# A change to a kernel

A Trainium2 kernel in raw Bass. Each change is traced through the code before it is run; then its result is given, and at the end why.

## The inputs

From the reference program:

~~~python
D_MODEL = 1024
BATCH = 1
SEQ = 512
DEPTH = 1
DEC_BATCH = 8
DEC_SEQ = 4
PAST_LEN = 2048
PAGE_SIZE = 128
HEAD_DIM = 64
ATTN_WIDTH = D_MODEL // 2
N_HEADS = ATTN_WIDTH // HEAD_DIM
CONV_WIDTH = D_MODEL - ATTN_WIDTH
CONV_K = 3
MIX_WIDTH = ATTN_WIDTH + CONV_WIDTH
IN_COLS = 3 * ATTN_WIDTH + 3 * CONV_WIDTH
BRANCHES = ((128, 1), (512, 4), (2048, 16))
W_MAX = 2048
Q_BLOCK = 128
ROPE_THETA = 10000.0
N_EXPERTS = 64
TOP_K = 8
N_GROUPS = 8
TOPK_GROUPS = 4
D_EXPERT = D_MODEL // 4
D_SHARED = D_EXPERT
ROUTED_SCALE = 2.5
MOE_BLOCK = 128
EPS = 1e-6
kernel_name = 'hymba_dilated_conv_moe_step'
_drawn_inputs = setup_inputs
def setup_inputs(seed: int = 0) -> dict:
    key = jax.random.key(seed)
    ks = jax.random.split(key, 24)
    def nrm(k, shape, scale):
        return jax.random.normal(k, shape, jnp.float32) * scale
    d = D_MODEL
    buf = min(W_MAX, PAST_LEN)
    return {
        'x_prompt': nrm(ks[0], (BATCH, SEQ, d), 1.0),
        'x_sample': nrm(ks[1], (DEC_BATCH, DEC_SEQ, d), 1.0),
        'c_prompt': nrm(ks[2], (BATCH, d), 1.0),
        'c_sample': nrm(ks[3], (DEC_BATCH, d), 1.0),
        'cache_k': nrm(ks[4], (DEPTH, DEC_BATCH, buf, N_HEADS, HEAD_DIM), 1.0),
        'cache_v': nrm(ks[5], (DEPTH, DEC_BATCH, buf, N_HEADS, HEAD_DIM), 1.0),
        'state_conv': nrm(ks[6], (DEPTH, DEC_BATCH, CONV_K - 1, CONV_WIDTH), 1.0),
        'w_ada': nrm(ks[7], (DEPTH, d, 6 * d), 0.5 * d ** -0.5),
        'b_ada': nrm(ks[8], (DEPTH, 6 * d), 0.02),
        'w_in': nrm(ks[9], (DEPTH, d, IN_COLS), d ** -0.5),
        'conv_w': nrm(ks[10], (DEPTH, CONV_K, CONV_WIDTH), CONV_K ** -0.5),
        'g_attn_out': 1.0 + nrm(ks[11], (DEPTH, ATTN_WIDTH), 0.02),
        'g_conv_out': 1.0 + nrm(ks[12], (DEPTH, CONV_WIDTH), 0.02),
        'w_out': nrm(ks[13], (DEPTH, MIX_WIDTH, d), MIX_WIDTH ** -0.5),
        'w_router': nrm(ks[14], (DEPTH, d, N_EXPERTS), d ** -0.5),
        'router_bias': nrm(ks[15], (DEPTH, N_EXPERTS), 0.01),
        'w_exp_gate': nrm(ks[16], (DEPTH, N_EXPERTS, d, D_EXPERT), d ** -0.5),
        'w_exp_up': nrm(ks[17], (DEPTH, N_EXPERTS, d, D_EXPERT), d ** -0.5),
        'w_exp_down': nrm(ks[18], (DEPTH, N_EXPERTS, D_EXPERT, d), D_EXPERT ** -0.5),
        'w_sh_gate': nrm(ks[19], (DEPTH, d, D_SHARED), d ** -0.5),
        'w_sh_up': nrm(ks[20], (DEPTH, d, D_SHARED), d ** -0.5),
        'w_sh_down': nrm(ks[21], (DEPTH, D_SHARED, d), D_SHARED ** -0.5),
        'g_final': 1.0 + nrm(ks[22], (d,), 0.02),
    }
def setup_inputs(seed=0):
    import zlib
    import numpy as np
    out = dict(_drawn_inputs(seed))
    spreads = {}
    factors = {'g_attn_out': 3.823, 'g_conv_out': 4.006, 'g_final': 2.812}
    for name, (base, spread) in spreads.items():
        noise = np.random.default_rng([zlib.crc32(name.encode()), seed]).standard_normal(out[name].shape)
        drawn = base * np.exp(spread * noise) if base else spread * noise
        out[name] = jnp.asarray(drawn.astype(out[name].dtype))
    for name, factor in factors.items():
        out[name] = (out[name] * factor).astype(out[name].dtype)
    return out
~~~

## The kernel

This version passes the check below. Parts that the changes do not touch are left out, as marked.

~~~python
import numpy as np
from contextlib import ExitStack
import concourse.bass as bass
from concourse import mybir
F32 = mybir.dt.float32
BF16 = mybir.dt.bfloat16
I32 = mybir.dt.int32
U32 = mybir.dt.uint32
ALU = mybir.AluOpType
ACT = mybir.ActivationFunctionType
AX = mybir.AxisListType
P = 128
D = 1024
KC = D // P
SEQ, DEC_B, DEC_T = 512, 8, 4
NS = DEC_B * DEC_T
NTOK = SEQ + NS
NPT = SEQ // P
NT = NPT + 1
HEADS, HD = 8, 64
W = HEADS * HD
WC = W // P
PAST, WIN = 2048, 512
WIN0 = PAST - WIN
SPARSE = WIN0 // 16
SK = WIN + 4 * SPARSE + NS
NE, TOPK, NGRP, GSZ = 64, 8, 8, 8
FE = 256
EPS = 1e-6
NADA, NIN = 12, 6
MAXB = (NTOK * TOPK + NE * (P - 1)) // P
TRIPS = -(-MAXB // 3)
OUTSIDE = 8192
BRANCHES = ((128, 1), (512, 4), (2048, 16))
C_ID, C_IOTA, C_BASE, C_TRI, C_ONE = 0, 128, 256, 384, 512
C_LOW, C_VALID, C_IP, C_TRIP, C_LP = 640, 704, 709, 710, 743
C_POW = C_LP + NT * 5
C_END = C_POW + 1
A_PM, A_PN = 0, 512
A_SM = 1024
A_SN = A_SM + 2 * SK
A_BD = A_SN + 2 * SK
A_SEL = A_BD + W
A_END = A_SEL + 2 * NS
def rows(t):
    return P if t < NPT else NS
def branch_count(dist):
    n = np.zeros(dist.shape, np.float32)
    for w, d in BRANCHES:
        n += (dist >= 0) & (dist <= w) & (dist % d == 0)
    return n
# ... lines 52 to 98 left out
def layer(nc, io):
    ctx = ExitStack()
    def sem(name):
        return ctx.enter_context(nc.semaphore(name))
    def keep(name, shape, dt=F32):
        return ctx.enter_context(nc.sbuf_tensor("sb_" + name, shape, dt))
    psum = ctx.enter_context(nc.psum_tensor("psum", [P, 8, 512], F32))
    mod_rows = nc.dram_tensor("mod_rows", (1 + DEC_B, 6 * D), F32, kind="Internal").ap()
    h_rows = nc.dram_tensor("h_rows", (NTOK, D), F32, kind="Internal").ap()
    expert_rows = nc.dram_tensor("expert_rows", (NTOK * TOPK, D), F32, kind="Internal").ap()
# ... lines 109 to 117 left out
    def store(eng, dst, src):
        n_stores[0] += 1
        return eng.dma_start(dst, src).then_inc(stored, 16)
    def bc_row(ap_row, n):
        return ap_row.broadcast_to([n, ap_row.shape[1]])
    def mod_sample(j):
        return mod_rows[1:1 + DEC_B, j * D:(j + 1) * D].unsqueeze(1).broadcast_to([DEC_B, DEC_T, D])
    def stage_1():
        st = ExitStack()
        def tmp(name, shape, dt=F32):
            return st.enter_context(nc.sbuf_tensor("sb_" + name, shape, dt))
# ... lines 129 to 167 left out
        with nc.Block() as block:
            @block.sync
            def _(sp):
                for n in range(NADA + NIN):
                    if n >= 4:
                        if n - 4 < NADA:
                            sp.wait_ge(w_used, n - 3)
                        else:
                            sp.wait_ge(proj, NT * (n - 3 - NADA))
                    src = (io["w_ada"][0][:, n * 512:(n + 1) * 512] if n < NADA else
                           io["w_in"][0][:, order[n - NADA] * W:(order[n - NADA] + 1) * W])
                    sp.dma_start(ring[:, n % 4], src.rearrange("(k p) n -> p k n", p=P)).then_inc(w_in[n % 4], 16)
                sp.wait_ge(qk_ok, 2 * NT)
                sp.wait_ge(v_ok, NT)
                for name, src in (("k", k_sb), ("v", v_sb)):
                    store(sp, io[name + "_prompt"].rearrange("a b (t p) h d -> p (a b t) (h d)", p=P), src[:, 0:NPT, :])
                    store(sp, io[name + "_sample"].rearrange("a b t h d -> (a b t) (h d)"), src[0:NS, NPT, :])
                sp.wait_ge(tail_sb, 1)
                store(sp, io["conv_prompt"].rearrange("a b t n -> (a b t) n"), tail_rows[0:2, :])
                store(sp, io["conv_sample"].rearrange("a b t n -> (a b t) n"), tail_rows[2:, :])
            @block.gpsimd
            def _(pool):
                pool.memset(v_sb[:, NPT, :], 0.0).then_inc(pads, 1)
                pool.memset(up[:, :, 0:2], 0.0).then_inc(pads, 1)
                pool.dma_start(rope[:, :, :, :], io["rope"].rearrange("p (a t n) -> p a t n", a=2, t=NT)).then_inc(small_in, 16)
                pool.dma_start(state[:, :], io["state_conv"].rearrange("a b t n -> (a b t) n")).then_inc(small_in, 16)
                for j in range(3):
                    pool.dma_start(convw[:, j, :], io["conv_w"][0, j].rearrange("(c p) -> p c", p=P),
                                   allow_slow_non_contiguous=True).then_inc(small_in, 16)
                for j, g in enumerate(("g_attn_out", "g_conv_out")):
                    pool.dma_start(gains[:, j, :], io[g][0].rearrange("(c p) -> p c", p=P),
                                   allow_slow_non_contiguous=True).then_inc(small_in, 16)
                for ready, dst, src in ((ms_ok, ss[:, 0], ss[:, 1]), (cms_ok, conv_r, cs)):
                    pool.wait_ge(ready, 1)
                    for r, a, b in ((P, 0, NPT), (NS, NPT, NT)):
                        pool.tensor_tensor(dst[0:r, a:b], src[0:r, a:b], cst[0:r, C_POW:C_POW + 1].broadcast_to([r, b - a]), ALU.pow).then_inc(rs_ok, 1)
                pool.wait_ge(rs_ok, 4)
            @block.scalar
            def _(act):
                act.dma_start(c_sb[0:1, 0, :], io["c_prompt"]).then_inc(c_in, 16)
                act.dma_start(c_sb[1:, 0, :], io["c_sample"]).then_inc(c_in, 16)
                act.dma_start(cst[:, :], io["cst"]).then_inc(cst_in, 16)
                act.dma_start(xh[:, 0:NPT, :], io["x_prompt"][0].rearrange("(t p) n -> p t n", p=P)).then_inc(x_in, 16)
                act.dma_start(xh[0:NS, NPT, :], io["x_sample"].rearrange("b t n -> (b t) n")).then_inc(x_in, 16)
                act.dma_start(mod, bc_row(io["b_ada"], 1 + DEC_B)).then_inc(bias_in, 16)
                act.wait_ge(c_in, 32)
                act.activation(c_sb[:, 1, :], c_sb[:, 0, :], ACT.Exp, scale=-1.0).then_inc(c_exp, 1)
                for n in range(NADA):
                    act.wait_ge(mod_ok, n + 1)
                    act.dma_start(mod_rows[:, n * 512:(n + 1) * 512], mod[:, n * 512:(n + 1) * 512]).then_inc(mod_out, 16)
                    if n == 3:
                        act.wait_ge(mod_out, 64)
                        for j, dst in ((0, bc_shift), (1, bc_scale)):
                            act.dma_start(dst[:, 0, :], bc_row(mod_rows[0:1, j * D:(j + 1) * D], P)).then_inc(bc_in, 16)
                            act.dma_start(dst[0:NS, 1, :], mod_sample(j)).then_inc(bc_in, 16)
                for t in range(NT):
                    act.wait_ge(hT_ps, 2 * t + 1)
                    act.copy(hT[:, 0:4, t * P:t * P + rows(t)],
                             psum[:, 3 + (2 * t) % 4, :].rearrange("p (k n) -> p k n", k=4)[:, :, 0:rows(t)]).then_inc(hT_a, 1)
                act.wait_ge(pads, 1)
                for t in range(NT):
                    act.wait_ge(proj, 2 * NT + t + 1)
                    act.copy(v_sb[0:rows(t), t, :], psum[0:rows(t), (2 * NT + t) % 3, :]).then_inc(v_ok, 1)
                for m in range(WC):
                    act.wait_ge(cmm, m + 1)
                    act.copy(hcT[:, m, 0:SEQ], psum[:, 3 + m % 2, :])
                    act.copy(hcT[:, m, SEQ:], psum[:, 5 + m % 2, 0:NS]).then_inc(hc_ok, 1)
                act.wait_ge(small_in, 7 * 16)
                for m in range(WC):
                    act.wait_ge(gcb_ok, WC + m + 1)
                    act.activation(hcT[:, m, :], convT[:, m, :], ACT.Square).then_inc(sq_ok, 1)
                    act.activation(convg[:, m, :], convT[:, m, :], ACT.Copy, scale=gains[:, 1, m:m + 1]).then_inc(sq_ok, 1)
                act.wait_ge(mod_out, NADA * 16)
            @block.vector
            def _(v):
                n_step = [0]
                def step(ins):
                    n_step[0] += 1
                    ins.then_inc(v_step, 1)
                def settle():
                    v.wait_ge(v_step, n_step[0])
# ... lines 249 to 265 left out
                settle()
                v.sem_inc(ms_ok, 1)
                v.wait_ge(bias_in, 16)
                for n in range(NADA):
# ... lines 270 to 292 left out
                for j, dst in ((0, q_sb), (1, k_sb)):
                    for t in range(NT):
# ... lines 295 to 309 left out
                        settle()
                        v.sem_inc(qk_ok, 1)
                v.wait_ge(pads, 2)
                v.wait_ge(st_ok, 1)
                for m in range(WC):
# ... lines 315 to 321 left out
                    settle()
                    v.sem_inc(gcb_ok, 1)
                    cp = convT[:, m, 0:SEQ]
                    cq = convT[:, m, SEQ:].rearrange("p (b t) -> p b t", b=DEC_B)
                    for j in range(3):
                        wj = convw[:, j, m:m + 1]
                        if j == 0:
                            step(v.tensor_scalar(cp, up[:, m, 0:SEQ], wj, None, ALU.mult))
                            step(v.tensor_scalar(cq, uss[:, :, 0:DEC_T], wj, None, ALU.mult))
                        else:
                            settle()
                            step(v.scalar_tensor_tensor(cp, up[:, m, j:j + SEQ], wj, cp, ALU.mult, ALU.add))
# ... lines 334 to 336 left out
                settle()
                v.sem_inc(tail_ok, 1)
                for m in range(WC):
                    v.wait_ge(cmm, 2 * WC + m + 1)
# ... lines 341 to 343 left out
                    settle()
                    v.sem_inc(gcb_ok, 1)
                v.wait_ge(tail_ps, 1)
                v.tensor_copy(tail_rows[:, :], psum[0:18, 0, :]).then_inc(tail_sb, 1)
# ... lines 348 to 350 left out
                settle()
                v.sem_inc(cms_ok, 1)
            @block.tensor
            def _(pe):
# ... lines 355 to 385 left out
                for j in range(3):
                    n = NADA + j
                    pe.wait_ge(w_in[n % 4], 16 * (n // 4 + 1))
                    for t in range(NT):
# ... lines 390 to 393 left out
                        if i >= 3:
                            if i - 3 < 2 * NT:
                                pe.wait_ge(qk_ok, i - 2)
                            else:
                                pe.wait_ge(v_ok, i - 2 - 2 * NT)
                        for k in range(KC):
# ... lines 400 to 402 left out
                for j in range(3):
                    n = NADA + 3 + j
                    pe.wait_ge(w_in[n % 4], 16 * (n // 4 + 1))
                    for m in range(WC):
                        i = j * WC + m
                        if i >= 2:
                            if i - 2 < WC:
                                pe.wait_ge(hc_ok, i - 1)
                            else:
                                pe.wait_ge(gcb_ok, i - 1 - WC)
                        for k in range(KC):
# ... lines 414 to 431 left out
    def load_expert(eng, dst, gate, up_, down, signal):
        gu = dst[:, 0:KC * 2 * FE].rearrange("p (k n) -> p k n", k=KC)
        eng.dma_start(gu[:, :, 0:FE], gate.rearrange("(k p) n -> p k n", p=P)).then_inc(signal, 16)
        eng.dma_start(gu[:, :, FE:], up_.rearrange("(k p) n -> p k n", p=P)).then_inc(signal, 16)
        eng.dma_start(dst[:, KC * 2 * FE:].rearrange("p (k n) -> p k n", k=2),
                      down.rearrange("(k p) n -> p k n", p=P)).then_inc(signal, 16)
    def stage_2():
        st = ExitStack()
        def tmp(name, shape, dt=F32):
            return st.enter_context(nc.sbuf_tensor("sb_" + name, shape, dt))
# ... lines 442 to 475 left out
        def load_cache(eng, dst, cache, b, signal):
            c = cache[0, b].rearrange("r h d -> r (h d)")
            eng.dma_start(dst[:, 0:4, :], c[WIN0:, :].rearrange("(p t) n -> p t n", t=4)).then_inc(signal, 16)
            eng.dma_start(dst[0:SPARSE, 4:8, :],
                          c[0:WIN0, :].rearrange("(j s) n -> j s n", s=16)[:, 0:4, :]).then_inc(signal, 16)
        with nc.Block() as block:
            @block.sync
            def _(sp):
                sp.dma_start(masks[:, :], io["masks"]).then_inc(masks_in, 16)
                def key(b):
                    if b >= 2:
                        sp.wait_ge(ssc, 4 * (b - 1))
                    load_cache(sp, kring[:, b % 2], io["cache_k"], b, k_in[b % 2])
                def value(b):
                    if b >= 4:
                        sp.wait_ge(spv, b - 3)
                    load_cache(sp, vring[:, b % 4], io["cache_v"], b, v_in[b % 4])
                for b in range(4):
                    if b == 1:
                        sp.wait_ge(stored, 6 * 16)
                    key(b)
                    value(b)
                for b in (4, 6):
                    key(b)
                    key(b + 1)
                    value(b)
                    value(b + 1)
                sp.wait_ge(ssc, 4 * DEC_B)
                sp.dma_start(wout, io["w_out"][0].rearrange("(k p) n -> p k n", p=P)).then_inc(wout_in, 16)
                sp.wait_ge(spv, 6)
                load_expert(sp, shared, io["w_sh_gate"][0], io["w_sh_up"][0], io["w_sh_down"][0], shared_in)
            @block.gpsimd
            def _(pool):
                pool.memset(qz[:, :, :, :], 0.0).then_inc(zeroed, 1)
                pool.memset(spT[:, 8, :], 0.0).then_inc(zeroed, 1)
            @block.scalar
            def _(act):
                for i in range(2 * WC):
                    act.wait_ge(turn_ps, i + 1)
                    act.copy((qT, kT)[i % 2][:, i // 2, :], psum[:, 4 + i % 2, :]).then_inc(turn_ok, 1)
                N = NPT * HEADS
                for n in range(N + 2):
                    if n < N:
                        act.wait_ge(sc_read, n + 1)
                        w = (n // HEADS + 1) * P
                        act.activation(probs[:, n % 3, 0:w], probs[:, n % 3, 0:w], ACT.Exp,
                                       bias=nmax[:, n:n + 1], scale=-1.0).then_inc(exp_ok, 1)
                    m = n - 2
                    if m >= 0:
                        act.wait_ge(pT_ps, m + 1)
                        if m >= 2:
                            act.wait_ge(pv, m - 1)
                        w = (m // HEADS + 1) * P
                        act.copy(pT[:, m % 2, 0:w], psum[:, 4 + m % 2, 0:w]).then_inc(pT_ok, 1)
                for g in range(2):
                    for e in range(16 * g, 16 * g + 16):
                        act.wait_ge(kt_ps, e + 1)
                        if e >= 2:
                            act.wait_ge(ssc, e - 1)
                        act.copy(KTs[:, e % 2, 0:WIN], psum[:, e % 2, :]).then_inc(kt_a, 1)
                    act.wait_ge(ssc_read, g + 1)
                    act.activation(sp_[:, :], sp_[:, :], ACT.Exp, bias=snm[:, g, 2:3], scale=-1.0).then_inc(sexp, 1)
                    act.wait_ge(spt_ps, g + 1)
                    act.copy(spT[:, 0:4, :], psum[:, 0, :].rearrange("p (t n) -> p t n", t=4)).then_inc(spt_a, 1)
            @block.vector
            def _(v):
                n_step = [0]
                def step(ins):
                    n_step[0] += 1
                    ins.then_inc(v_step, 1)
                def settle():
                    v.wait_ge(v_step, n_step[0])
# ... lines 548 to 554 left out
                settle()
                v.sem_inc(new_ok, 1)
                v.wait_ge(masks_in, 16)
                N = NPT * HEADS
                def finish_tile(i):
                    v.wait_ge(pv, HEADS * (i + 1))
                    step(v.reciprocal(rden[:, i * HEADS:(i + 1) * HEADS], den[:, i * HEADS:(i + 1) * HEADS]))
                    settle()
                    v.tensor_tensor(attn[:, i, :].rearrange("p (h d) -> p h d", h=HEADS),
                                    psum[:, 6 + i % 2, :].rearrange("p (h d) -> p h d", h=HEADS),
                                    rden[:, i * HEADS:(i + 1) * HEADS].unsqueeze(2).broadcast_to([P, HEADS, HD]),
                                    ALU.mult).then_inc(pv_read, 1)
# ... lines 567 to 618 left out
            def _(pe):
# ... lines 620 to 632 left out
                N = NPT * HEADS
# ... lines 634 to 675 left out
                for g in range(2):
# ... lines 677 to 703 left out
                    for b in range(4 * g, 4 * g + 4):
                        lo = 32 * (b % 4)
                        pe.wait_ge(v_in[b % 4], 32 * (b // 4 + 1))
                        for t in range(9):
                            k = P if t < 4 or t == 8 else SPARSE
                            rhs = vring[0:k, b % 4, t, :] if t < 8 else v_sb[:, NPT, :]
                            last = pe.matmul(psum[lo:lo + 32, 6 + g, :], spT[0:k, t, lo:lo + 32], rhs,
                                             start=(t == 0), stop=(t == 8))
# ... lines 712 to 718 left out
    def stage_3():
        st = ExitStack()
        def tmp(name, shape, dt=F32):
            return st.enter_context(nc.sbuf_tensor("sb_" + name, shape, dt))
# ... lines 723 to 753 left out
        erun = [cf[:, 960 + 96 * n:960 + 96 * (n + 1)] for n in range(2)]
        nblk, cnt, first = (cf[:, 1152 + 64 * n:1152 + 64 * (n + 1)] for n in range(3))
        grp = cf[:, 1344:1384].rearrange("p (t g) -> p t g", t=NT)
        gok = cf[:, 1384:1424].rearrange("p (t g) -> p t g", t=NT)
        gneg = cf[:, 1424:1464].rearrange("p (t g) -> p t g", t=NT)
        top = cf[:, 1464:1504].rearrange("p (t g) -> p t g", t=NT)
        gsum, grec = cf[:, 1504:1509], cf[:, 1509:1514]
        blkf, tripf = cf[:, 1514:1515], cf[:, 1515:1516]
        maskb = cf[:, 1520:1520 + 160].bitcast(BF16).rearrange("p (t e) -> p t e", t=NT)
        trib = cf[:, 1680:1680 + 64].bitcast(BF16)
        oneb = cf[:, 1744:1744 + 64].bitcast(BF16)
        DN0 = 2 * NT
        names = ("x_in bc_in small_in ams rs an_ok aT_ps aT_ok prod_c prod_a tc_ok x2_ok ms h2_ok h2_ps h2_a h2_v logit "
                 "ex_ok zeroed mask_ok cnt_ps blk_ok tab_ps tab_ok table_ok consts_ok "
                 "sgu ssil shid sht shT  "
                 "list_mm list_ok oh_ok idx_ok xt_ps xt_a xt_v gu sil_ok hid_ok ht_ps ht_ok dn out_a out_v pick_ok go").split()
        s = {n: sem("s3_" + n) for n in names}
        h_out = [sem(f"s3_h_out{i}") for i in range(2)]
        w_in = [sem(f"s3_w{i}") for i in range(3)]
        gath = [sem(f"s3_gath{i}") for i in range(3)]
        scat = [sem(f"s3_scat{i}") for i in range(3)]
        v_step = sem("s3_v_step")
        def trips(eng):
            eng.wait_ge(s["tab_ok"], 1)
            return eng.value_load(tab[0:1, P:P + 1], min_val=0, max_val=TRIPS)
        def expert_of(eng, b):
            return eng.value_load(tab[0:1, bass.ds(b, 1)], min_val=0, max_val=NE - 1)
        def who(v, b, u):
            e = expert_of(v, b)
            v.tensor_tensor(blk[:, u, :].unsqueeze(2), gpos[:, :, bass.ds(e, 1)],
                            cst[:, bass.ds(b + C_BASE, 1)].unsqueeze(1).broadcast_to([P, NT, 1]), ALU.subtract).then_inc(s["blk_ok"], 1)
            v.tensor_copy(pick[:, u, :, :].unsqueeze(2), table[:, :, bass.ds(e, 1), :]).then_inc(s["pick_ok"], 1)
            v.wait_ge(s["blk_ok"], b + 1)
            for t in range(NT):
                last = v.tensor_scalar(oh[:, u, t, :], cst[:, C_IOTA:C_IOTA + P], blk[:, u, t:t + 1], None, ALU.is_equal)
            last.then_inc(s["oh_ok"], 1)
        def fill_list(pe, b, u):
            pe.wait_ge(s["oh_ok"], b + 1)
            pe.wait_ge(s["pick_ok"], b + 1)
            pe.wait_ge(s["list_ok"], b)
            for t in range(NT):
                last = pe.matmul(psum[:, 6, 0:9], oh[:, u, t, :], pick[:, u, t, :], start=(t == 0), stop=(t == NT - 1))
            last.then_inc(s["list_mm"], 1)
        def read_list(v, b, u):
            v.wait_ge(s["list_mm"], b + 1)
            v.tensor_reduce(got[:, u, :], psum[:, 6, 0:9].rearrange("p (a c) -> p a c", a=3), AX.X, ALU.add).then_inc(s["list_ok"], 1)
            v.wait_ge(s["list_ok"], b + 1)
            v.tensor_scalar(idx[:, u, 0:1], got[:, u, 0:1], float(OUTSIDE), None, ALU.add).then_inc(s["idx_ok"], 1)
            v.tensor_scalar(idx[:, u, 1:2], got[:, u, 1:2], float(TOPK * OUTSIDE), None, ALU.add).then_inc(s["idx_ok"], 1)
        def gather(pool, b, u, last_row):
            pool.wait_ge(s["idx_ok"], 2 * b + 2)
            pool.sem_inc(s["go"], 1)
            pool.indirect_dma_start(xg[:, u, :], None, h_rows, bass.IndirectOffsetOnAxis(ap=idx[:, u, 0:1], axis=0),
                                    bounds_check=last_row, oob_is_err=False).then_inc(gath[u], 16)
        def turn_rows(pe, b, u, arrived):
            pe.wait_ge(gath[u], arrived)
            for k in range(KC):
                last = pe.transpose(psum[:, 1 + k // 4, (k % 4) * P:(k % 4 + 1) * P], xg[:, u, k * P:(k + 1) * P], ident)
                if k % 4 == 3:
                    last.then_inc(s["xt_ps"], 1)
        def take_rows_a(act, b, u):
            act.wait_ge(s["xt_ps"], 2 * b + 1)
            act.copy(xT[:, u, 0:4, :], psum[:, 1, :].rearrange("p (k n) -> p k n", k=4)).then_inc(s["xt_a"], 1)
        def take_rows_v(v, b, u):
            v.wait_ge(s["xt_ps"], 2 * b + 2)
            v.tensor_copy(xT[:, u, 4:8, :], psum[:, 2, :].rearrange("p (k n) -> p k n", k=4)).then_inc(s["xt_v"], 1)
        def gate_up(pe, bank, r, lhs, w, done):
            gu = w[:, 0:KC * 2 * FE].rearrange("p (k n) -> p k n", k=KC)
            for k in range(KC):
                last = pe.matmul(psum[0:r, bank, :], lhs(k), gu[:, k, :], start=(k == 0), stop=(k == KC - 1))
            last.then_inc(done, 1)
        def down(pe, r, w, done, waits):
            dn = w[:, KC * 2 * FE:].rearrange("p (k n) -> p k n", k=2)
            for n in range(2):
                waits(n)
                for k in range(2):
                    last = pe.matmul(psum[0:r, 4 + n, :], hidT[:, k, 0:r], dn[:, k, n * 512:(n + 1) * 512],
                                     start=(k == 0), stop=(k == 1))
                last.then_inc(done, 1)
        def turn_hidden(pe, r, done):
            for k in range(2):
                last = pe.transpose(psum[:, 3, k * P:k * P + r], hid[0:r, k * P:(k + 1) * P], ident[0:r, 0:r])
            last.then_inc(done, 1)
        with nc.Block() as block:
            @block.sync
            def _(sp):
                sp.dma_start(x2[:, 0:NPT, :], io["x_prompt"][0].rearrange("(t p) n -> p t n", p=P)).then_inc(s["x_in"], 16)
                sp.dma_start(x2[0:NS, NPT, :], io["x_sample"].rearrange("b t n -> (b t) n")).then_inc(s["x_in"], 16)
                for n, j in enumerate((2, 3, 4)):
                    sp.dma_start(bc[:, n, 0, :], bc_row(mod_rows[0:1, j * D:(j + 1) * D], P)).then_inc(s["bc_in"], 16)
                    sp.dma_start(bc[0:NS, n, 1, :], mod_sample(j)).then_inc(s["bc_in"], 16)
                sp.dma_start(wr[:, :, :], io["w_router"][0].rearrange("(k p) n -> p k n", p=P)).then_inc(s["small_in"], 16)
                sp.dma_start(bias[:, :], bc_row(io["router_bias"], P)).then_inc(s["small_in"], 16)
                for t in range(NT):
                    sp.wait_ge(s["h2_ok"], t + 1)
                    sp.dma_start(h_rows[t * P:t * P + rows(t), :], work[0:rows(t), 1 + t % 2, :]).then_inc(h_out[t % 2], 16)
                nb = trips(sp)
                with sp.Fori(0, TRIPS) as i:
                    with sp.If(nb > i):
                        for u in range(3):
                            b = 3 * i + u
                            e = expert_of(sp, b)
                            sp.wait_ge(s["dn"], 2 * (b - 2) + DN0)
                            load_expert(sp, wslot[(u + 1) % 3],
                                        io["w_exp_gate"][0, bass.ds(e, 1)].rearrange("a d f -> (a d) f"),
                                        io["w_exp_up"][0, bass.ds(e, 1)].rearrange("a d f -> (a d) f"),
                                        io["w_exp_down"][0, bass.ds(e, 1)].rearrange("a d f -> (a d) f"), w_in[u])
            @block.gpsimd
            def _(pool):
                pool.memset(table[:, :, :, :].rearrange("p t e c -> p (t e c)"), 0.0).then_inc(s["zeroed"], 1)
                pool.wait_ge(s["zeroed"], 1)
                for t in range(NT):
                    pool.tensor_copy(table[:, t, :, 0:5],
                                     cst[:, C_LP + 5 * t:C_LP + 5 * t + 5].unsqueeze(1).broadcast_to([P, NE, 5])).then_inc(s["consts_ok"], 1)
                minus_half = cst[:, C_POW:C_POW + 1]
                def inverse_root(dst, src):
                    n = dst.shape[1]
                    pool.tensor_tensor(dst, src, minus_half[0:dst.shape[0]].broadcast_to([dst.shape[0], n]), ALU.pow).then_inc(s["rs"], 1)
                pool.wait_ge(s["ams"], 1)
                inverse_root(ss[:, 1, 0:NPT], ss[:, 0, 0:NPT])
                inverse_root(ss[0:NS, 1, NPT:], ss[0:NS, 0, NPT:])
                for t in range(NT):
                    pool.wait_ge(s["ms"], t + 1)
                    inverse_root(ss[0:rows(t), 3, t:t + 1], ss[0:rows(t), 2, t:t + 1])
                pool.wait_ge(s["h2_ps"], 2 * NT)
                pool.wait_ge(s["prod_a"], NT)
                pool.memset(cf[:, 0:1152], 0.0).then_inc(s["zeroed"], 1)
                pool.memset(scores, 1.0).then_inc(s["zeroed"], 1)
                for n in range(2):
                    pool.wait_ge(h_out[n], 16 * (3 - n))
                pool.memset(xg[:, :, :], 0.0).then_inc(s["zeroed"], 1)
                last_row, last_expert_row = pool.to_reg(NTOK - 1), pool.to_reg(NTOK * TOPK - 1)
                pool.wait_ge(s["zeroed"], 4)
                gather(pool, 0, 0, last_row)
                gather(pool, 1, 1, last_row)
                nb = trips(pool)
                with pool.Fori(0, TRIPS) as i:
                    with pool.If(nb > i):
                        for u in range(3):
                            b = 3 * i + u
                            pool.wait_ge(s["xt_ps"], 2 * b)
                            gather(pool, b + 2, (u + 2) % 3, last_row)
                            pool.wait_ge(s["out_a"], b + 1 + NT)
                            pool.wait_ge(s["out_v"], b + 1 + NT)
                            pool.sem_inc(s["go"], 1)
                            pool.indirect_dma_start(expert_rows, bass.IndirectOffsetOnAxis(ap=idx[:, u, 1:2], axis=0),
                                                    out[:, u, :], None, bounds_check=last_expert_row,
                                                    oob_is_err=False).then_inc(scat[u], 16)
                each, ahead = pool.snap(16 * nb), pool.snap(16 * nb + 16)
                for u in range(3):
                    pool.wait_ge(scat[u], each)
                for u in range(2):
                    pool.wait_ge(gath[u], ahead)
                pool.wait_ge(gath[2], each)
                pool.wait_ge(s["go"], 6 * nb + 2)
            @block.scalar
            def _(act):
                act.wait_ge(s["rs"], 2)
                for t in range(NT):
                    r = rows(t)
                    act.activation(attn[0:r, t, :], attn[0:r, t, :], ACT.Copy, scale=ss[0:r, 1, t:t + 1]).then_inc(s["an_ok"], 1)
                def take_attn(t):
                    act.wait_ge(s["aT_ps"], t + 1)
                    for c in range(WC):
                        last = act.activation(aT[:, t % 2, c, 0:rows(t)], psum[:, 0, c * P:c * P + rows(t)], ACT.Copy,
                                              scale=gains[:, 0, c:c + 1])
                    last.then_inc(s["aT_ok"], 1)
                def take_norm(t):
                    act.wait_ge(s["h2_ps"], 2 * t + 1)
                    act.copy(h2T[:, 0:4, t * P:t * P + rows(t)],
                             psum[:, 6, :].rearrange("p (k n) -> p k n", k=4)[:, :, 0:rows(t)]).then_inc(s["h2_a"], 1)
                for t in range(NT):
                    r = rows(t)
                    take_attn(t)
                    act.wait_ge(s["prod_c"], t + 1)
                    if t:
                        act.wait_ge(s["x2_ok"], t)
                    act.activation(work[0:r, 0, :], psum[0:r, 4:6, :].rearrange("p a n -> p (a n)"), ACT.Copy,
                                   scale=conv_r[0:r, t:t + 1]).then_inc(s["tc_ok"], 1)
                    if t:
                        take_norm(t - 1)
                take_norm(NT - 1)
                act.wait_ge(s["logit"], NT)
                act.wait_ge(s["zeroed"], 3)
                act.activation(scores[:, 0:NPT, :], psum[:, 1, 0:NPT * NE].rearrange("p (t e) -> p t e", t=NPT), ACT.Exp, scale=-1.0)
                act.activation(scores[0:NS, NPT, :], psum[0:NS, 1, NPT * NE:NT * NE], ACT.Exp, scale=-1.0).then_inc(s["ex_ok"], 1)
                def shared(t):
                    r = rows(t)
                    act.wait_ge(s["sgu"], t + 1)
                    if t:
                        act.wait_ge(s["shid"], t)
                    act.activation(sil[0:r], psum[0:r, 7 * (t % 2), 0:FE], ACT.Silu).then_inc(s["ssil"], 1)
                    act.wait_ge(s["sht"], t + 1)
                    if t:
                        act.wait_ge(s["dn"], 2 * t)
                    act.copy(hidT[:, :, 0:r], psum[:, 3, 0:2 * P].rearrange("p (k n) -> p k n", k=2)[:, :, 0:r]).then_inc(s["shT"], 1)
                    act.wait_ge(s["dn"], 2 * t + 1)
                    act.copy(ysh[0:r, t, 0:512], psum[0:r, 4, :]).then_inc(s["out_a"], 1)
                for t in range(NT):
                    shared(t)
                take_rows_a(act, 0, 0)
                nb = trips(act)
                with act.Fori(0, TRIPS) as i:
                    with act.If(nb > i):
                        for u in range(3):
                            b = 3 * i + u
                            act.wait_ge(s["gu"], b + 1)
                            act.activation(sil, psum[:, 0, 0:FE], ACT.Silu).then_inc(s["sil_ok"], 1)
                            take_rows_a(act, b + 1, (u + 1) % 3)
                            act.wait_ge(s["ht_ps"], b + 1)
                            act.copy(hidT, psum[:, 3, 0:2 * P].rearrange("p (k n) -> p k n", k=2)).then_inc(s["ht_ok"], 1)
                            act.wait_ge(s["dn"], 2 * b + 1 + DN0)
                            act.wait_ge(scat[u], 16 * i)
                            act.activation(out[:, u, 0:512], psum[:, 4, :], ACT.Copy, scale=got[:, u, 2:3]).then_inc(s["out_a"], 1)
            @block.vector
            def _(v):
                n_step = [0]
                def step(ins):
                    n_step[0] += 1
                    ins.then_inc(v_step, 1)
                    v.wait_ge(v_step, n_step[0])
                for t in range(NT):
                    r = rows(t)
                    step(v.tensor_tensor_reduce(work[0:r, 1, 0:W], attn[0:r, t, :], attn[0:r, t, :], 1.0, 0.0,
                                                ALU.mult, ALU.add, ss[0:r, 2, t:t + 1]))
                step(v.tensor_scalar(ss[:, 0, 0:NPT], ss[:, 2, 0:NPT], 1.0 / W, EPS, ALU.mult, ALU.add))
                step(v.tensor_scalar(ss[0:NS, 0, NPT:], ss[0:NS, 2, NPT:], 1.0 / W, EPS, ALU.mult, ALU.add))
                v.sem_inc(s["ams"], 1)
                v.wait_ge(s["rs"], 2)
                v.wait_ge(s["bc_in"], 6 * 16)
# ... lines 984 to 986 left out
                def residual(t):
# ... lines 988 to 994 left out
                    step(v.tensor_tensor(h, psum[0:r, 2:4, :].rearrange("p a n -> p (a n)"), work[0:r, 0, :], ALU.add))
                    v.sem_inc(s["x2_ok"], 1)
                    step(v.tensor_tensor(h, h, bc[0:r, 0, a, :], ALU.mult))
                    step(v.tensor_tensor(x2[0:r, t, :], x2[0:r, t, :], h, ALU.add))
                    step(v.tensor_tensor_reduce(h, x2[0:r, t, :], x2[0:r, t, :], 1.0, 0.0, ALU.mult, ALU.add, ss[0:r, 0, t:t + 1]))
                    step(v.tensor_scalar(ss[0:r, 2, t:t + 1], ss[0:r, 0, t:t + 1], 1.0 / D, EPS, ALU.mult, ALU.add))
                    v.sem_inc(s["ms"], 1)
                    v.wait_ge(s["rs"], 3 + t)
                    step(v.scalar_tensor_tensor(h, x2[0:r, t, :], ss[0:r, 3, t:t + 1], bc[0:r, 2, a, :], ALU.mult, ALU.mult))
                    step(v.tensor_tensor(h, h, bc[0:r, 1, a, :], ALU.add))
                    v.sem_inc(s["h2_ok"], 1)
                def take_norm(t):
                    v.wait_ge(s["h2_ps"], 2 * t + 2)
                    v.tensor_copy(h2T[:, 4:8, t * P:t * P + rows(t)],
                                  psum[:, 7, :].rearrange("p (k n) -> p k n", k=4)[:, :, 0:rows(t)]).then_inc(s["h2_v"], 1)
# ... lines 1010 to 1039 left out
                def choose():
# ... lines 1041 to 1066 left out
                    step(v.tensor_copy(oneb, cst[:, C_ONE:C_ONE + P]))
                    v.sem_inc(s["mask_ok"], 1)
                def running(a, b, width, first):
                    step(v.tensor_copy(a[..., 32:], first))
                    for n in (1, 2, 4, 8, 16, 32):
                        step(v.tensor_tensor(b[..., 32:], a[..., 32:], a[..., 32 - n:width - n], ALU.add))
                        a, b = b, a
                    return a
                def fill_table():
                    total = running(run[0], run[1], 96, mask)
                    v.wait_ge(s["consts_ok"], NT)
                    step(v.tensor_tensor(table[:, :, :, 5], total[..., 32:], mask, ALU.subtract))
                    step(v.tensor_copy(table[:, :, :, 6], gate))
                    step(v.tensor_tensor(ra, gate, table[:, :, :, 6], ALU.subtract))
                    step(v.tensor_copy(table[:, :, :, 7], ra))
                    step(v.tensor_tensor(rb, ra, table[:, :, :, 7], ALU.subtract))
                    step(v.tensor_copy(table[:, :, :, 8], rb))
                    v.sem_inc(s["table_ok"], 1)
                def queues():
                    v.wait_ge(s["cnt_ps"], 1)
# ... lines 1087 to 1102 left out
                    step(v.tensor_copy(tab[0:1, P:P + 1], tripf[0:1, :]))
                    v.sem_inc(s["table_ok"], 1)
                    v.wait_ge(s["tab_ps"], 1)
                    step(v.tensor_copy(tab[0:1, 0:P], psum[0:1, 2, 384:512]))
                    v.sem_inc(s["tab_ok"], 1)
                parts = [groups, choose, fill_table, queues]
                parts[0]()
                for t in range(NT):
# ... lines 1111 to 1114 left out
                    v.tensor_tensor(hid[0:r], psum[0:r, 7 * (t % 2), FE:], sil[0:r], ALU.mult).then_inc(s["shid"], 1)
                    v.wait_ge(s["dn"], 2 * t + 2)
                    v.tensor_copy(ysh[0:r, t, 512:], psum[0:r, 5, :]).then_inc(s["out_v"], 1)
                    if t + 1 < len(parts):
                        parts[t + 1]()
                    if t == 3:
                        who(v, 0, 0)
                        who(v, 1, 1)
                        read_list(v, 0, 0)
                        read_list(v, 1, 1)
                take_rows_v(v, 0, 0)
                nb = trips(v)
                with v.Fori(0, TRIPS) as i:
                    with v.If(nb > i):
                        for u in range(3):
                            b = 3 * i + u
                            w = (u + 2) % 3
                            v.wait_ge(s["list_mm"], b)
                            who(v, b + 2, w)
                            v.wait_ge(s["sil_ok"], b + 1)
                            v.tensor_tensor(hid, psum[:, 0, FE:], sil, ALU.mult).then_inc(s["hid_ok"], 1)
                            if u == 0:
                                v.wait_ge(scat[w], 16 * i)
                            else:
                                v.wait_ge(scat[w], 16 * i + 16)
                            read_list(v, b + 2, w)
                            take_rows_v(v, b + 1, (u + 1) % 3)
                            v.wait_ge(s["dn"], 2 * b + 2 + DN0)
                            v.wait_ge(scat[u], 16 * i)
                            v.tensor_scalar(out[:, u, 512:], psum[:, 5, :], got[:, u, 2:3], None, ALU.mult).then_inc(s["out_v"], 1)
            @block.tensor
            def _(pe):
                pe.wait_ge(wout_in, 16)
                for t in range(NT + 1):
                    if t < NT:
                        r = rows(t)
                        pe.wait_ge(s["an_ok"], t + 1)
                        if t:
                            pe.wait_ge(s["aT_ok"], t)
                        for c in range(WC):
                            last = pe.transpose(psum[:, 0, c * P:c * P + r], attn[0:r, t, c * P:(c + 1) * P], ident[0:r, 0:r])
                        last.then_inc(s["aT_ps"], 1)
                        if t:
                            pe.wait_ge(s["tc_ok"], t)
# ... lines 1159 to 1194 left out
                for t in range(NT):
# ... lines 1196 to 1209 left out
                    if t == 2:
                        pe.wait_ge(s["mask_ok"], 1)
                        for a in range(NT):
                            for c in range(a + 1):
                                pe.matmul(psum[:, 2, a * NE:(a + 1) * NE], trib if c == a else oneb, maskb[:, c, :],
                                          start=(c == 0), stop=(c == a))
                        for c in range(NT):
# ... lines 1217 to 1219 left out
                    def free(n):
                        if t:
                            pe.wait_ge(s[("out_a", "out_v")[n]], t)
                    down(pe, r, wslot[0], s["dn"], free)
                pe.wait_ge(s["tab_ok"], 1)
                turn_rows(pe, 0, 0, 16)
                nb = trips(pe)
                with pe.Fori(0, TRIPS) as i:
                    with pe.If(nb > i):
                        for u in range(3):
                            b = 3 * i + u
                            n1 = (u + 1) % 3
                            w = wslot[n1]
                            pe.wait_ge(w_in[u], 48 * i + 48)
                            pe.wait_ge(s["xt_a"], b + 1)
                            pe.wait_ge(s["xt_v"], b + 1)
                            gate_up(pe, 0, P, lambda k: xT[:, u, k, :], w, s["gu"])
                            fill_list(pe, b + 2, (u + 2) % 3)
                            turn_rows(pe, b + 1, n1, 16 * i + (16 if u < 2 else 32))
                            pe.wait_ge(s["hid_ok"], b + 1)
                            turn_hidden(pe, P, s["ht_ps"])
                            pe.wait_ge(s["ht_ok"], b + 1)
                            down(pe, P, w, s["dn"], lambda n: pe.wait_ge(s[("out_a", "out_v")[n]], b + NT))
        stage_4(x2, ysh, h2T[:, :, :].rearrange("p k n -> p (k n)"), work)
        st.close()
    def stage_4(x2, ysh, room, work):
# ... lines 1246 to 1249 left out
        H = TOPK // 2
# ... lines 1251 to 1256 left out
        with nc.Block() as block:
            @block.sync
            def _(sp):
                sp.dma_start(gate2[:, 0, :], bc_row(mod_rows[0:1, 5 * D:], P)).then_inc(bc_in, 16)
                sp.dma_start(gate2[0:NS, 1, :], mod_sample(5)).then_inc(bc_in, 16)
                sp.dma_start(gfin, bc_row(io["g_final"].unsqueeze(0), P)).then_inc(bc_in, 16)
                for t in range(NT):
                    r = rows(t)
                    if t >= 3:
                        sp.wait_ge(y_ok, t - 2)
                    for a, signal in ((0, first_in), (H, second_in)):
                        sp.dma_start(ring[0:r, t % 3, a:a + H, :],
                                     rows_of[t * P:t * P + r, a:a + H, :]).then_inc(signal[t % 3], 16)
                sp.wait_ge(stored, 16 * n_stores[0])
            @block.gpsimd
            def _(pool):
                for t in range(NT):
                    r = rows(t)
                    pool.wait_ge(ms, t + 1)
                    pool.tensor_tensor(ss[0:r, 2, t:t + 1], ss[0:r, 1, t:t + 1], cst[0:r, C_POW:C_POW + 1], ALU.pow).then_inc(rs, 1)
            @block.scalar
            def _(act):
                for t in range(NT):
                    act.wait_ge(y_ok, t + 1)
                    dst = (io["y_prompt"][0, t * P:(t + 1) * P, :] if t < NPT else
                           io["y_sample"].rearrange("b t n -> (b t) n"))
                    act.dma_start(dst, work[0:rows(t), t % 2, :]).then_inc(y_out[t % 2], 16)
                act.wait_ge(y_out[0], 3 * 16)
                act.wait_ge(y_out[1], 2 * 16)
            @block.tensor
            def _(pe):
                for t in range(NT):
                    r = rows(t)
                    pe.wait_ge(first_in[t % 3], 16 * (t // 3 + 1))
                    if t >= 2:
                        pe.wait_ge(sum_read, t - 1)
                    for n in range(2):
                        cols = slice(n * 512, (n + 1) * 512)
                        pe.matmul(psum[0:r, 2 * (t % 2) + n, :], ident[0:r, 0:r], ysh[0:r, t, cols], start=True, stop=False)
                        for k in range(H):
                            last = pe.matmul(psum[0:r, 2 * (t % 2) + n, :], ident[0:r, 0:r], ring[0:r, t % 3, k, cols],
                                             start=False, stop=(k == H - 1))
                    last.then_inc(sums, 1)
            @block.vector
            def _(v):
                n_step = [0]
                def step(ins):
                    n_step[0] += 1
                    ins.then_inc(v_step, 1)
                    v.wait_ge(v_step, n_step[0])
                for t in range(NT):
                    r, b = rows(t), 2 * (t % 2)
                    y = work[0:r, t % 2, :]
                    v.wait_ge(second_in[t % 3], 16 * (t // 3 + 1))
                    if t >= 2:
                        v.wait_ge(y_out[t % 2], 16 * (t // 2))
                    step(v.tensor_tensor(y, ring[0:r, t % 3, H, :], ring[0:r, t % 3, H + 1, :], ALU.add))
                    for k in range(H + 2, TOPK):
                        step(v.tensor_tensor(y, y, ring[0:r, t % 3, k, :], ALU.add))
                    v.wait_ge(sums, t + 1)
                    step(v.tensor_tensor(y, psum[0:r, b:b + 2, :].rearrange("p a n -> p (a n)"), y, ALU.add))
                    v.sem_inc(sum_read, 1)
                    if t == 0:
                        v.wait_ge(bc_in, 48)
                    step(v.tensor_tensor(y, y, gate2[0:r, t // NPT, :], ALU.mult))
                    step(v.tensor_tensor(x2[0:r, t, :], x2[0:r, t, :], y, ALU.add))
                    step(v.tensor_tensor_reduce(y, x2[0:r, t, :], x2[0:r, t, :], 1.0, 0.0, ALU.mult, ALU.add, ss[0:r, 0, t:t + 1]))
                    step(v.tensor_scalar(ss[0:r, 1, t:t + 1], ss[0:r, 0, t:t + 1], 1.0 / D, EPS, ALU.mult, ALU.add))
                    v.sem_inc(ms, 1)
                    v.wait_ge(rs, t + 1)
                    v.scalar_tensor_tensor(y, x2[0:r, t, :], ss[0:r, 2, t:t + 1], gfin[0:r], ALU.mult, ALU.mult).then_inc(y_ok, 1)
    kv = ExitStack()
    keeps = {n: kv.enter_context(nc.sbuf_tensor("sb_" + n, [P, NT, W], F32)) for n in "kv"}
# ... lines 1330 to 1334 left out
_INS = ['x_prompt', 'x_sample', 'c_prompt', 'c_sample', 'cache_k', 'cache_v', 'state_conv', 'w_ada', 'b_ada',
        'w_in', 'conv_w', 'g_attn_out', 'g_conv_out', 'w_out', 'w_router', 'router_bias', 'w_exp_gate',
        'w_exp_up', 'w_exp_down', 'w_sh_gate', 'w_sh_up', 'w_sh_down', 'g_final']
_OUTS = {'y_prompt': (1, SEQ, D), 'y_sample': (DEC_B, DEC_T, D),
# ... lines 1339 to 1341 left out
def build(nc, shapes):
    io = {n: nc.dram_tensor(n, s, F32, kind="ExternalInput").ap() for n, s in shapes.items()}
    io |= {n: nc.dram_tensor(n, s, F32, kind="ExternalOutput").ap() for n, s in _OUTS.items()}
    layer(nc, io)
def kernel(**inputs):
    import concourse.bacc as bacc
    from concourse.bass_utils import run_bass_kernel_spmd
    arrays = {n: np.ascontiguousarray(inputs[n]) for n in _INS}
    for n, a in zip(("cst", "masks", "rope"), constants()):
        arrays[n] = a
    nc = bacc.Bacc("TRN2", target_bir_lowering=False, num_devices=1)
    build(nc, {n: a.shape for n, a in arrays.items()})
    r = run_bass_kernel_spmd(nc, [arrays], core_ids=[0])
    return tuple(r.results[0][n] for n in _OUTS)
~~~

## The check

Each version is built for the chip and then run in the instruction-level simulator with its race detector on. The run must end, and the outputs must be finite and agree with the reference within bounds. A version can fail by a data race, a semaphore race, a deadlock, NaN or inf, wrong values, a read of memory that it has not written, or a refusal by the build. The simulator fills memory that was never written with NaN and refuses most reads of bytes that still belong to an earlier tile.

## Change 1, to the kernel above

~~~diff
--- before.py
+++ after.py
@@ -766,7 +766,7 @@
         names = ("x_in bc_in small_in ams rs an_ok aT_ps aT_ok prod_c prod_a tc_ok x2_ok ms h2_ok h2_ps h2_a h2_v logit "
                  "ex_ok zeroed mask_ok cnt_ps blk_ok tab_ps tab_ok table_ok consts_ok "
                  "sgu ssil shid sht shT  "
-                 "list_mm list_ok oh_ok idx_ok xt_ps xt_a xt_v gu sil_ok hid_ok ht_ps ht_ok dn out_a out_v pick_ok go").split()
+                 "list_mm list_ok oh_ok idx_ok xt_ps xt_a xt_v gu sil_ok hid_ok ht_ps ht_ok dn out_a out_v pick_ok go slot_free").split()
         s = {n: sem("s3_" + n) for n in names}
         h_out = [sem(f"s3_h_out{i}") for i in range(2)]
         w_in = [sem(f"s3_w{i}") for i in range(3)]
@@ -790,7 +790,8 @@
         def fill_list(pe, b, u):
             pe.wait_ge(s["oh_ok"], b + 1)
             pe.wait_ge(s["pick_ok"], b + 1)
-            pe.wait_ge(s["list_ok"], b)
+            if not isinstance(b, int) or b:
+                pe.wait_ge(s["list_ok"], b)
             for t in range(NT):
                 last = pe.matmul(psum[:, 6, 0:9], oh[:, u, t, :], pick[:, u, t, :], start=(t == 0), stop=(t == NT - 1))
             last.then_inc(s["list_mm"], 1)
@@ -882,6 +883,7 @@
                 for n in range(2):
                     pool.wait_ge(h_out[n], 16 * (3 - n))
                 pool.memset(xg[:, :, :], 0.0).then_inc(s["zeroed"], 1)
+                pool.sem_inc(s["slot_free"], 3)
                 last_row, last_expert_row = pool.to_reg(NTOK - 1), pool.to_reg(NTOK * TOPK - 1)
                 pool.wait_ge(s["zeroed"], 4)
                 gather(pool, 0, 0, last_row)
@@ -891,7 +893,7 @@
                     with pool.If(nb > i):
                         for u in range(3):
                             b = 3 * i + u
-                            pool.wait_ge(s["xt_ps"], 2 * b)
+                            pool.wait_ge(s["xt_ps"], 2 * b + 2)
                             gather(pool, b + 2, (u + 2) % 3, last_row)
                             pool.wait_ge(s["out_a"], b + 1 + NT)
                             pool.wait_ge(s["out_v"], b + 1 + NT)
@@ -899,13 +901,14 @@
                             pool.indirect_dma_start(expert_rows, bass.IndirectOffsetOnAxis(ap=idx[:, u, 1:2], axis=0),
                                                     out[:, u, :], None, bounds_check=last_expert_row,
                                                     oob_is_err=False).then_inc(scat[u], 16)
+                            pool.wait_ge(scat[u], 16 * i + 16)
+                            pool.sem_inc(s["slot_free"], 1)
                 each, ahead = pool.snap(16 * nb), pool.snap(16 * nb + 16)
-                for u in range(3):
-                    pool.wait_ge(scat[u], each)
                 for u in range(2):
                     pool.wait_ge(gath[u], ahead)
                 pool.wait_ge(gath[2], each)
                 pool.wait_ge(s["go"], 6 * nb + 2)
+                pool.wait_ge(s["slot_free"], 3 * nb + 3)
             @block.scalar
             def _(act):
                 act.wait_ge(s["rs"], 2)
@@ -963,7 +966,7 @@
                             act.wait_ge(s["ht_ps"], b + 1)
                             act.copy(hidT, psum[:, 3, 0:2 * P].rearrange("p (k n) -> p k n", k=2)).then_inc(s["ht_ok"], 1)
                             act.wait_ge(s["dn"], 2 * b + 1 + DN0)
-                            act.wait_ge(scat[u], 16 * i)
+                            act.wait_ge(s["slot_free"], b + 1)
                             act.activation(out[:, u, 0:512], psum[:, 4, :], ACT.Copy, scale=got[:, u, 2:3]).then_inc(s["out_a"], 1)
             @block.vector
             def _(v):
@@ -1129,18 +1132,14 @@
                         for u in range(3):
                             b = 3 * i + u
                             w = (u + 2) % 3
-                            v.wait_ge(s["list_mm"], b)
+                            v.wait_ge(s["list_mm"], b + 1)
                             who(v, b + 2, w)
                             v.wait_ge(s["sil_ok"], b + 1)
                             v.tensor_tensor(hid, psum[:, 0, FE:], sil, ALU.mult).then_inc(s["hid_ok"], 1)
-                            if u == 0:
-                                v.wait_ge(scat[w], 16 * i)
-                            else:
-                                v.wait_ge(scat[w], 16 * i + 16)
+                            v.wait_ge(s["slot_free"], b + 3)
                             read_list(v, b + 2, w)
                             take_rows_v(v, b + 1, (u + 1) % 3)
                             v.wait_ge(s["dn"], 2 * b + 2 + DN0)
-                            v.wait_ge(scat[u], 16 * i)
                             v.tensor_scalar(out[:, u, 512:], psum[:, 5, :], got[:, u, 2:3], None, ALU.mult).then_inc(s["out_v"], 1)
             @block.tensor
             def _(pe):
~~~

### Trace

1. The diff, in order.
- `names` gains `slot_free`, one more semaphore in stage 3.
- `fill_list`: the wait on `list_ok` is skipped when `b` is the Python int 0. This touches bank 6.
- Pool preamble: `pool.sem_inc(s["slot_free"], 3)` after the memset of `xg`.
- Pool loop: the `xt_ps` threshold goes from 2b to 2b+2, ahead of the gather into `xg` slot (u+2)%3.
- Pool loop: after each scatter, a wait for `scat[u]` at 16i+16, then `slot_free` += 1.
- Pool tail: the three `scat` waits are removed and `slot_free >= 3*nb+3` is added.
- Scalar: the `scat[u] >= 16i` wait before writing `out[:, u, 0:512]` becomes `slot_free >= b+1`.
- Vector: `list_mm` goes from b to b+1. The `scat[w]` pair becomes `slot_free >= b+3` before `read_list`. The `scat[u]` wait before `out[:, u, 512:]` is gone.

2. The semaphore supply. The printed `names` list holds 49 entries with the new one; `h_out`, `w_in`, `gath`, `scat` and `v_step` add 12, giving 61 for stage 3. The Trainium skill's overview gives 256 hardware semaphores per NeuronCore, of which some are reserved. The other stages' declarations are partly left out, but the names used there look like a few dozen each at most, so one more likely leaves room.

3. `fill_list` with b = 0. Does the skipped wait carry an order? `pe.wait_ge(s["list_ok"], 0)` is met by the initial value and orders nothing. For b = 1 the int is truthy, so the wait for 1 stays. In the loop, `b + 2` is built from the register of `Fori`, so it is not an int and the wait remains. At b = 0 in the loop that is `list_ok >= 2`, given by `read_list(v, 1, 1)`. Bank 6 is therefore rewritten only after `tensor_reduce` has read it.

4. The value of `slot_free`. It is 3 after the preamble. Pool's pass for block b adds one after its scatter has landed, so the value after block b is b+4:
- after block 0: 4
- after block 1: 5
- after block 2: 6
- after block 3nb-1: 3nb+3

Only Pool's sequencer raises it, in program order. No other engine can stand in for a missing increment, and nothing clears it.

5. Is the scatter really complete at the increment? `pool.wait_ge(scat[u], 16 * i + 16)` stands between the DMA and the `sem_inc`. Block b = 3i+u is the (i+1)-th scatter on `scat[u]`, so the full count is 16(i+1). The earlier scatter on that semaphore was waited for on the same queue, so two in-flight DMAs cannot mix their sixteenths. This is the condition that the Trainium skill's DMA page states for "all data landed". The wait and the increment are both sequencer work on Pool, and the needed order is DMA completion, which the wait supplies.

6. Scalar's write to `out[:, u, 0:512]`. The previous user of slot u is block b-3, whose scatter is complete at (b-3)+4 = b+1. The line waits exactly for b+1. Trips: b = 0, 1, 2 wait for 1, 2, 3, all covered by the preamble's 3, and no scatter has used those slots. b = 3 waits for 4, after scatter 0. b = 7 waits for 8, after scatter 4, same slot 1. The threshold matches.

7. Vector's write to `out[:, u, 512:]`, whose own wait is removed. Earlier in the same pass, Vector has passed `v.wait_ge(s["slot_free"], b + 3)`, which implies scatter b-1 and all before it, b-3 included. The later line on the same queue inherits that.

8. `read_list(v, b+2, w)` writes `got[:, w]` and `idx[:, w]`. Slot w last belonged to block b-1. What reads it?
- The scatter of b-1 reads `idx[:, w, 1:2]` and is complete at (b-1)+4 = b+3.
- The gather of b-1 reads `idx[:, w, 0:1]`. PE waited for its `gath` before turning its rows, and Pool waited for `xt_ps` 2(b-1)+2 in pass b-1, before that `slot_free` increment.
- Scalar and Vector read `got[:, w, 2:3]` for their `out` halves. Pool waits for `out_a` and `out_v` at b+NT before scatter b-1.

At b = 0 the wait is 3 and slot 2 is fresh. At b = 1 the wait is 4 and slot 0 had scatter 0. At b = 2 the wait is 5 and slot 1 had scatter 1. The old pair said the same: for u = 0, 16i on slot 2 is scatter b-1.

9. `list_mm >= b+1` before `who(v, b+2, w)`. The `oh` and `pick` slots being overwritten were last read by PE's fill of block b-1, the b-th increment. The new threshold is one higher. Could that block Vector? At b = 0 it needs 1, and Vector's `read_list(v, 1, 1)` has already waited for 2. At pass b, the previous pass's `read_list(b+1)` waited for b+2. The new wait is always met.

10. `xt_ps >= 2b+2` in Pool. `xg` slot (u+2)%3 held block b-1, whose turning gives 2b, so the reuse is safe. Is block b's turning independent of the gather held back here? At b = 0 it is `turn_rows(pe, 0, 0, 16)` before the loop, needing only gather 0. At b it happens in PE's pass b-1, needing gather b, which Pool issued in pass b-2. On the last block, 6nb is needed and PE's pass 3nb-2 gives it. No cycle closes here.

11. A wider cycle through Pool's new blocking wait on the scatter? Take pass 1.
- Vector writes `hid`, then waits for `slot_free` 4. Pool's pass 0 needs `idx_ok` 6 (Vector pass 0), `out_a` and `out_v` at 1+NT (both pass 0), then the DMA itself. None needs Vector's pass 1.
- PE's pass 1 needs gather 2, issued early in Pool's pass 0, for `turn_rows(2)`.
- PE's pass 2 turns block 3, whose gather belongs to Pool's pass 1. That follows scatter 0's completion and Vector's `read_list(3)`. PE's fill of block 3 comes in pass 1 before `turn_rows`, needing `who(3)`, which Vector issues before its `slot_free` wait.

General pass: Vector b needs Pool b-1, which needs Vector and Scalar b-1. Scalar b needs Pool b-3. Every edge goes to an earlier pass, or to an earlier line of the same one. It costs overlap, not progress.

12. The tail. The `scat` waits dropped there are covered by the in-loop wait for every block executed, including 3nb-3 to 3nb-1, each at 16nb. `slot_free` then stands at 3nb+3, which is what the last line asks. `each` is still used for `gath[2]`, with nb gathers there, and `ahead` for slots 0 and 1, with nb+1 each. `go` is 2 + 6nb as before. Stage 4's reads of `expert_rows` therefore follow complete scatters. The expression `3 * nb + 3` has the same form as the adjoining `6 * nb + 2`.

13. The preamble's placement. `sem_inc(slot_free, 3)` may fire while the memset of `xg` runs. Does any waiter take it as cover for `xg`? The guarded data are `out`, `got` and `idx`, and gathers are held by `zeroed >= 4`. An increment of 3 is not printed elsewhere on `sem_inc`. A small doubt about the builder remains.

14. Weighing. No fault was found. Per-slot scatter counts are replaced by one ordered counter whose thresholds come out exactly at the needed block. The riskiest new access is the write of `got` and `idx` in `read_list(v, b + 2, w)` against scatter b-1, closed by `v.wait_ge(s["slot_free"], b + 3)` behind Pool's `scat[u]` wait. The forecast is that the version passes.

Verdict before the run: it passes the check (chance of passing: 93 in 100).

### Result

The version passed the check.

## Why change 1 passed

A near version deadlocked:

~~~text
DeadlockException: Deadlock detected!
simulate(): machine quiescent with 5 timeline(s) still parked — deadlock:
  The program has branches, so an instruction said to be still to come may never run.
  Core 0: PL is stuck at I-2948 (EventSemaphore): s3_scat0 (Sem234) is 400 and must be >= 416. Everything found on this core that adds to it has run; PL I-2888 (DMACopy, kernel.py:901) is the last in program order.
[cut]
~~~

From that version to this one:

~~~diff
--- before.py
+++ after.py
@@ -905,6 +905,4 @@
                             pool.sem_inc(s["slot_free"], 1)
                 each, ahead = pool.snap(16 * nb), pool.snap(16 * nb + 16)
-                for u in range(3):
-                    pool.wait_ge(scat[u], ahead)
                 for u in range(2):
                     pool.wait_ge(gath[u], ahead)
~~~

The new blocking wait in Pool's loop and the tail wait are where this could most easily hang. Each trip issues one scatter per slot, so the wait `pool.wait_ge(scat[u], 16 * i + 16)` asks for exactly the scatters already issued on that semaphore. After block b `slot_free` is b+4, and the tail's `3 * nb + 3` is the value after the last block. The thresholds `b + 1` for Scalar and `b + 3` for Vector name scatters b-3 and b-1, so no engine waits for a later pass, and `out`, `idx` and `got` are not rewritten under a live scatter.

The near version kept a tail loop `pool.wait_ge(scat[u], ahead)`, with `ahead` equal to 16nb+16. Its message shows `s3_scat0` at 400 and needing 416, with every increment run: 25 scatters, so nb is 25 if that is the trip count. `ahead` fits the gathers of slots 0 and 1, each of which has one issued before the loop; no scatter is issued ahead. This version has no such loop: the in-loop waits already cover every scatter. The rule, a threshold no higher than the increments issued, comes from the code and the message. A full count meaning that the data has landed is the Trainium skill's DMA page. The chip was not run.

The trace in hindsight. The forecast was right. Steps 4, 5 and 12 decided it, with step 11 on cycles.

Step 2 is false: "The printed `names` list holds 49 entries with the new one" should be 50 (18 + 9 + 5 + 18), and "giving 61 for stage 3" should be 62; the conclusion is unaffected. Its "a few dozen each" for other stages rested on left-out lines and was a guess.

The result settles step 13's doubt about an increment of 3, for the builder and simulator, and the doubt about semaphore supply. The near run bears out step 12's count of 16nb for the scatters of each slot: the 16nb+16 of `ahead` is reached only by the gathers of slots 0 and 1.

To carry over. When waits on DMA semaphores are moved or replaced by one counter, count the DMAs issued per slot, including those before the loop, and check that every in-loop and tail threshold equals what that slot's own DMAs can reach.
